# A change to a kernel

A Trainium2 kernel in Tile for eight cores. Each change is traced through the code before it is run; then its result is given, and at the end why.

## The inputs

From the reference program:

~~~python
D_MODEL = 2048
BATCH = 1
SEQ = 256
DEPTH = 1
D_SSM = 1024
SSM_GROUP = 16
N_SSM_GROUPS = D_SSM // SSM_GROUP
SSM_STATE = 64
DT_MIN = 1e-3
DT_MAX = 1e-1
N_HEADS = 8
HEAD_DIM = 128
D_ATT = N_HEADS * HEAD_DIM
Q_BLOCK = 128
N_BRANCHES = 2
D_IN_PROJ = D_SSM + 3 * D_ATT + N_BRANCHES * D_MODEL
N_EXPERT_GROUPS = 4
EXPERTS_PER_GROUP = 8
N_EXPERTS = N_EXPERT_GROUPS * EXPERTS_PER_GROUP
TOP_K_IN_GROUP = 2
D_FF_EXPERT = 512
EPS = 1e-6
kernel_name = "hybrid_s5_stickbreaking_hmoe_block"
~~~

The reference program's inputs, by name, type and shape, before any split over the cores:

~~~text
x: bfloat16 [1, 256, 2048]
attn_norm_g: bfloat16 [1, 2048]
w_in: bfloat16 [1, 2048, 8192]
lambda_re: bfloat16 [1, 64, 64]
lambda_im: bfloat16 [1, 64, 64]
log_dt: bfloat16 [1, 64]
ssm_b_re: bfloat16 [1, 64, 64, 16]
ssm_b_im: bfloat16 [1, 64, 64, 16]
ssm_c_re: bfloat16 [1, 64, 16, 64]
ssm_c_im: bfloat16 [1, 64, 16, 64]
ssm_d: bfloat16 [1, 1024]
w_glu: bfloat16 [1, 1024, 1024]
q_norm_g: bfloat16 [1, 128]
k_norm_g: bfloat16 [1, 128]
w_branch_ssm: bfloat16 [1, 1024, 2048]
w_branch_att: bfloat16 [1, 1024, 2048]
w_out: bfloat16 [1, 2048, 2048]
ffn_norm_g: bfloat16 [1, 2048]
router_group_w: bfloat16 [1, 2048, 4]
router_group_b: bfloat16 [1, 4]
router_expert_w: bfloat16 [1, 2048, 32]
router_expert_b: bfloat16 [1, 32]
expert_w_gate: bfloat16 [1, 32, 2048, 512]
expert_w_up: bfloat16 [1, 32, 2048, 512]
expert_w_down: bfloat16 [1, 32, 512, 2048]
~~~

## The kernel

This version passes the check below. Lines that stand in the diff are not repeated here, as marked.

~~~python
from concourse import mybir
import concourse.bass as bass
from concourse.kernels.custom_comms.mesh import tile_mesh_allgather_device, tile_mesh_alltoall_device
ACT = mybir.ActivationFunctionType
ALU = mybir.AluOpType
AX = mybir.AxisListType
f32, bf, f16 = mybir.dt.float32, mybir.dt.bfloat16, mybir.dt.float16
u32 = mybir.dt.uint32
G8 = [list(range(8))]
C8 = ("core_a", "core_b", "hbm")
EPS = 1e-6
MAGIC = 12582912.0
TWO_PI = 6.283185
CAP = 64
DEPTH = 4
def input_shard_spec():
    return {
        "lambda_re": (None, C8, None), "lambda_im": (None, C8, None), "log_dt": (None, C8),
        "ssm_b_re": (None, C8, None, None), "ssm_b_im": (None, C8, None, None),
        "ssm_c_re": (None, C8, None, None), "ssm_c_im": (None, C8, None, None),
        "ssm_d": (None, C8), "w_glu": (None, None, C8),
        "w_branch_ssm": (None, None, C8), "w_branch_att": (None, None, C8), "w_out": (None, None, C8),
        "router_group_w": (None, C8, None), "router_expert_w": (None, C8, None),
        "expert_w_gate": (None, C8, None, None), "expert_w_up": (None, C8, None, None),
        "expert_w_down": (None, C8, None, None),
    }
def kernel(tc, ins, outs):
    with tc.manual_schedule():
        body(tc, ins, outs)
def body(tc, ins, outs):
# ... lines 31 to 46 stand in the diff
    def tt(o, a, b, op, eng=None):
# ... lines 48 to 60 stand in the diff
        if len(flight) >= DEPTH:
            tc.add_manual_dep(i.ins, flight[-DEPTH].ins.name, SYNC, reason="depth")
        flight.append(i)
        return i
    def small(name, shape, src, eng=P):
# ... lines 66 to 87 stand in the diff
        tl = tile(name, [128, 16, w], bf, tag)
        for h in range(2):
            src = w_in[1024 * h:1024 * h + 1024, bass.ds(pid * w + base, w)]
            big(out=tl[:, 8 * h:8 * h + 8, :], in_=src.rearrange("(j p) c -> p j c", p=128))
        return tl
    wu = load_win("wu", 0, 128)
    wq = load_win("wq", 1024, 128)
    wk = load_win("wk", 2048, 128)
    wv = load_win("wv", 3072, 128)
    def rowload(name, src, kt, w, step, tag=None):
        tl = tile(name, [128, kt, w], bf, tag)
        s_ = src.rearrange("(j p) c -> p j c", p=128)
# ... lines 100 to 107 stand in the diff
    wo = rowload("wo", ins["w_out"][0], 16, 256, 4)
    GU = ("expert_w_gate", "expert_w_up")
    def load_gu(e, tags):
        per = 32 // len(tags)
        got = []
        for n, tg_ in enumerate(tags):
            c, k0 = divmod(n * per, 16)
            tl = tile(f"gu{e}_{n}", [128, per, 512], bf, tg_)
            src = ins[GU[c]][0, e].rearrange("(j p) c -> p j c", p=128)
            for h in range(0, per, 2):
                big(out=tl[:, h:h + 2, :], in_=src[:, k0 + h:k0 + h + 2, :])
# ... lines 119 to 139 stand in the diff
    onesf = tile("onesf", [128, 128])
    P.memset(onesf[:], 1.0)
    def t4(name):
        return tile(name, [128, 4])
    lr, li, dt, a0, mag, fr, frt = (t4(n) for n in ("lr", "li", "dt", "a0", "mag", "fr", "frt"))
    V.tensor_copy(out=lr[:], in_=lrb[:])
    V.tensor_copy(out=li[:], in_=lib[:])
    S.activation(out=dt[:], in_=ldt_b[:], func=ACT.Exp)
    tt(a0[:], lr[:], dt[:], ALU.mult)
    S.activation(out=mag[:], in_=a0[:], func=ACT.Exp)
    V.scalar_tensor_tensor(out=fr[:], in0=li[:], scalar=1.0 / 6.283185307179586, in1=dt[:], op0=ALU.mult, op1=ALU.mult)
    def wrap(dst, src, tmp):
        V.tensor_scalar(out=tmp, in0=src, scalar1=MAGIC, scalar2=None, op0=ALU.add)
        V.tensor_scalar(out=tmp, in0=tmp, scalar1=MAGIC, scalar2=None, op0=ALU.subtract)
        V.tensor_tensor(out=dst, in0=src, in1=tmp, op=ALU.subtract)
    wrap(fr[:], fr[:], frt[:])
    sc1 = tile("sc1", [128, 2, 4])
    den, t1, t2, cr, ci, ar, ai = (t4(n) for n in ("den", "t1", "t2", "cr", "ci", "ar", "ai"))
    fa = t4("fa")
    S.activation(out=fa[:], in_=fr[:], func=ACT.Abs)
    S.activation(out=sc1[:, 0, :], in_=fr[:], func=ACT.Sin, scale=TWO_PI)
    S.activation(out=sc1[:, 1, :], in_=fa[:], func=ACT.Sin, scale=-TWO_PI, bias=hpi[:])
    tt(t1[:], lr[:], lr[:], ALU.mult, P)
    tt(t2[:], li[:], li[:], ALU.mult, P)
    tt(den[:], t1[:], t2[:], ALU.add, P)
    V.reciprocal(out=den[:], in_=den[:])
    tt(ar[:], mag[:], sc1[:, 1, :], ALU.mult, P)
    P.tensor_scalar(out=ar[:], in0=ar[:], scalar1=1.0, scalar2=None, op0=ALU.subtract)
    tt(ai[:], mag[:], sc1[:, 0, :], ALU.mult, P)
    tt(t1[:], ar[:], lr[:], ALU.mult, P)
    tt(t2[:], ai[:], li[:], ALU.mult, P)
    tt(cr[:], t1[:], t2[:], ALU.add, P)
    tt(cr[:], cr[:], den[:], ALU.mult, P)
    tt(t1[:], ai[:], lr[:], ALU.mult, P)
    tt(t2[:], ar[:], li[:], ALU.mult, P)
    tt(ci[:], t1[:], t2[:], ALU.subtract, P)
    tt(ci[:], ci[:], den[:], ALU.mult, P)
    ph, pht = tile("ph", [128, 4, 256]), tile("pht", [128, 4, 256])
    SN, CS = tile("SN", [128, 4, 256]), tile("CS", [128, 4, 256])
    def phases():
        for j in range(4):
            V.tensor_scalar(out=ph[:, j, :], in0=io[:], scalar1=fr[:, j:j + 1], scalar2=None, op0=ALU.mult)
        wrap(ph[:], ph[:], pht[:])
    def sincos():
# ... lines 184 to 227 stand in the diff
            V.tensor_scalar(out=hT[:, kt, :], in0=src, scalar1=g1[:, kt:kt + 1], scalar2=None, op0=ALU.mult)
        else:
            S.activation(out=hT[:, kt, :], in_=src, func=ACT.Copy, scale=g1[:, kt:kt + 1])
    def hl(kt, eng=None):
        if eng is P:
            hm = tile(f"hm{kt}", [128, 256], f32, ("tga", "tgs")[kt % 2])
            S.activation(out=hm[:], in_=pxt[kt // 4][:, kt % 4, :], func=ACT.Copy, scale=g1[:, kt:kt + 1])
            tt(hL[:, kt, :], hm[:], hT[:, kt, :], ALU.subtract, P)
            return
        V.scalar_tensor_tensor(out=hL[:, kt, :], in0=pxt[kt // 4][:, kt % 4, :], scalar=g1[:, kt:kt + 1],
                                        in1=hT[:, kt, :], op0=ALU.mult, op1=ALU.subtract)
    ssq, rstd = tile("ssq", [128, 2]), tile("rstd", [128, 2])
    sqj = tile("sqj", [128, 2048], bf, "zGt")
    phases()
    for kt in range(0, 16, 2):
        ht(kt, False)
    sincos()
# ... lines 245 to 251 stand in the diff
    V.scalar_tensor_tensor(out=sqk[:], in0=xt[0][:], scalar=1.0, in1=xt[0][:], op0=ALU.mult, op1=ALU.mult,
                           accum_out=ssq[:, 0:1])
    def inv_rms(dst, src, n):
        V.tensor_scalar(out=dst, in0=src, scalar1=1.0 / n, scalar2=EPS, op0=ALU.mult, op1=ALU.add)
        S.activation(out=dst, in_=dst, func=ACT.Ln)
# ... lines 257 to 284 stand in the diff
        csb = CS[:, j:j + 1, :].to_broadcast([128, 2, 256])
        snb = SN[:, j:j + 1, :].to_broadcast([128, 2, 256])
        pbu = pbus[j]
        tt(m1[:], pbu[:], csb, ALU.mult)
        tt(m2[:], pbu[:], snb, ALU.mult)
        tt(m1[:, 0, :], m1[:, 0, :], m2[:, 1, :], ALU.add)
        tt(m1[:, 1, :], m1[:, 1, :], m2[:, 0, :], ALU.subtract)
# ... lines 292 to 349 stand in the diff
        for i in range(2):
            S.activation(out=sc3[:], in_=pqs[t][:, i, :], func=ACT.Square, scale=rstd[:, t:t + 1],
                         accum_out=ssk[:, 2 * t + i:2 * t + i + 1])
        S.activation(out=vt[:, t, 0, :], in_=pqs[t][:, 2, :], func=ACT.Copy, scale=rstd[:, t:t + 1])
    inv_rms(tot[:], ssk[:], 128.0)
# ... lines 355 to 363 stand in the diff
            T.transpose(pt[:, 128 * t:128 * t + 128], qn[:], idf[:])
        hi_ = tile(f"qh{i}", [128, 256], f16)
        lo_ = tile(f"ql{i}", [128, 256], bf)
# ... lines 367 to 380 stand in the diff
    S.activation(out=ab[:], in_=pz[:], func=ACT.Abs)
    S.activation(out=ab[:], in_=ab[:], func=ACT.Exp, scale=-1.0)
    S.activation(out=ln[:], in_=ab[:], func=ACT.Ln, bias=1.0)
    S.activation(out=zf[:], in_=yT[:], func=ACT.Gelu_apprx_tanh)
# ... lines 385 to 397 stand in the diff
    spm = tile("spm", [128, 384], f32, "ab")
    tt(spm[:], sp[:], mask[:], ALU.mult)
    V.tensor_copy(out=sph[:], in_=spm[:])
    tt(spl[:], spm[:], sph[:], ALU.subtract)
    V.scalar_tensor_tensor(out=lw[:], in0=pz[:], scalar=0.0, in1=ln[:], op0=ALU.min, op1=ALU.subtract)
# ... lines 403 to 409 stand in the diff
        T.matmul(ptl[:, 128:256], lhsT=onesb[:], rhs=s_[:, 256:384], start=False, stop=n == 1)
    for n, s_ in enumerate((sph, spl)):
        T.matmul(ptl[:, 256:384], lhsT=lo_tri[:], rhs=s_[:, 256:384], start=n == 0, stop=n == 1)
    tt(lw[:], lw[:], ptl[:], ALU.subtract)
    we = tile("we", [128, 384], f32, "ln")
# ... lines 415 to 429 stand in the diff
    th = tile("th", [128, 256], f32, "uT")
    S.activation(out=th[:], in_=pgl[:], func=ACT.Tanh, scale=0.5)
    ysh = tile("ysh", [128, 256], f16)
    V.scalar_tensor_tensor(out=ysh[:], in0=th[:], scalar=1.0, in1=zf[:], op0=ALU.add, op1=ALU.mult)
    ysG = tile("ysG", [128, 8, 256], f16, "xa1")
    allgather(ysG[:], ysh[:], "R p f -> S p R f", "ys")
    allgather(yaG[:], yah[:], "R p f -> S p R f", "ya")
    tg = {}
    for nm in "as":
        t_ = tile(f"tg{nm}", [128, 2, 256])
# ... lines 440 to 455 stand in the diff
    P.tensor_scalar(out=rio[:], in0=io[:, 0:4], scalar1=-1.0, scalar2=8.0, op0=ALU.mult, op1=ALU.add)
    P.tensor_copy(out=ow[:], in_=io[:, bass.ds(pvp * 4, 4)])
    rbf = f4("rbf", rbb)
    g2o = f4("g2o", g2o_b)
# ... lines 460 to 470 stand in the diff
    xoT = tile("xoT", [128, 2, 256], f32, "p2", 2)
# ... lines 472 to 478 stand in the diff
    ma, ms = tile("ma", [128, 2, 256], f32, "m1", 2), tile("ms", [128, 2, 256], f32, "m2", 2)
# ... lines 480 to 497 stand in the diff
    for t in range(2):
        for i in range(2):
            T.matmul(pl[:, t, 0:36], lhsT=x1T[:, i, 128 * t:128 * t + 128], rhs=rwg[:, i, :], start=i == 0, stop=i == 1)
    for t in range(2):
        for i in range(2):
            T.matmul(pl[:, t, 36:37], lhsT=x1s[:, i, 128 * t:128 * t + 128], rhs=onesf[:, 0:1], start=i == 0, stop=i == 1)
    lg = tile("lg", [128, 2, 37])
    lgc = V.tensor_copy(out=lg[:], in_=pl[:, :, 0:37])
    lgG = tile("lgG", [128, 8, 74], f32, "tgs")
    allgather(lgG[:], lg[:].rearrange("p t c -> p (t c)"), "R p f -> S p R f", "lg")
# ... lines 508 to 519 stand in the diff
    V.tensor_reduce(out=ls[:].rearrange("p t c -> p (t c)"), in_=lgG[:].rearrange("p r f -> p f r"), axis=AX.X, op=ALU.add)
    r2 = rt("r2", [128, 2])
# ... lines 522 to 528 stand in the diff
    gd = rt("gd", [128, 2, 4])
    tt(gd[:], gl, gmx[:].unsqueeze(2).to_broadcast([128, 2, 4]), ALU.subtract)
    gn = rt("gn", [128, 2, 4])
    S.activation(out=gn[:], in_=gd[:], func=ACT.Exp)
    pri = rt("pri", [128, 2, 4])
    V.scalar_tensor_tensor(out=pri[:], in0=gd[:], scalar=0.0, in1=rio[:].unsqueeze(1).to_broadcast([128, 2, 4]),
                           op0=ALU.is_ge, op1=ALU.mult)
    pmx = rt("pmx", [128, 2])
    V.tensor_reduce(out=pmx[:], in_=pri[:], axis=AX.X, op=ALU.max)
    tt(pri[:], pri[:], pmx[:].unsqueeze(2).to_broadcast([128, 2, 4]), ALU.subtract)
    EL = rt("EL", [128, 2, 4, 8])
    V.scalar_tensor_tensor(out=EL[:], in0=pri[:].unsqueeze(3).to_broadcast([128, 2, 4, 8]), scalar=1e30,
                           in1=L[:, :, 4:36].rearrange("p t (g e) -> p t g e", g=4), op0=ALU.mult, op1=ALU.add)
    mx = rt("mx", [128, 2, 8])
    mi = rt("mi", [128, 2, 8], u32)
    mif = rt("mif", [128, 2, 2])
    for t in range(2):
        V.max(out=mx[:, t, :], in_=EL[:, t].rearrange("p g e -> p (g e)"))
# ... lines 547 to 553 stand in the diff
    tt(o1[:], owb, mif[:, :, 0:1].to_broadcast([128, 2, 4]), ALU.is_equal)
# ... lines 555 to 566 stand in the diff
    for t in range(2):
        v4 = lambda a: a[:, t, :].rearrange("p (e c) -> p e c", e=4)
# ... lines 569 to 578 stand in the diff
                         start=t == 0, stop=t == 1)
            kt = 2 * kp + i
            if i == 0:
                S.activation(out=XT(kt), in_=pg[:, i, :], func=ACT.Copy, scale=g2[:, kt:kt + 1])
            else:
                V.tensor_scalar(out=XT(kt), in0=pg[:, i, :], scalar1=g2[:, kt:kt + 1], scalar2=None, op0=ALU.mult)
    md = rt("md", [128, 2])
    gtop = rt("gtop", [128, 2])
    V.tensor_reduce(out=gtop[:], in_=gn[:], axis=AX.X, op=ALU.add)
    tt(md[:], mx[:, :, 1], mx[:, :, 0], ALU.subtract)
    e1 = rt("e1", [128, 2])
    e2 = rt("e2", [128, 2])
    S.activation(out=e2[:], in_=md[:], func=ACT.Exp)
    V.scalar_tensor_tensor(out=e1[:], in0=e2[:], scalar=1.0, in1=gtop[:], op0=ALU.add, op1=ALU.mult)
    V.reciprocal(out=e1[:], in_=e1[:])
    tt(e2[:], e2[:], e1[:], ALU.mult)
    cw = rt("cw", [128, 2, 4])
    for t in range(2):
        v4 = lambda a: a[:, t, :].rearrange("p (e c) -> p e c", e=4)
        V.tensor_scalar(out=cw[:, t, :], in0=o1[:, t, :], scalar1=e1[:, t:t + 1], scalar2=None, op0=ALU.mult)
# ... lines 599 to 612 stand in the diff
                    T.matmul(ph_[:, ft, c, :], lhsT=gu[e](c, kt)[:, 128 * ft:128 * ft + 128], rhs=XT(kt)[:, 64 * e:64 * e + 64],
                             start=kt == 0, stop=kt == 15)
        sg = cst.tile([128, 4, 64], f32, name="sg", tag="mask")
        S.activation(out=sg[:], in_=ph_[:, :, 0, :], func=ACT.Silu)
# ... lines 617 to 646 stand in the diff
                    T.matmul(pd[64 * ee:64 * ee + 64, :], lhsT=hid[e][:, ft, :], rhs=wdc[dc][e][:, ft, :],
                             start=ft == 0, stop=ft == 3)
            if pr == 0:
                S.copy(out=oc[:, pr, :], in_=pd[:])
            else:
# ... lines 652 to 658 stand in the diff
            i_ = psc[:].rearrange("p (s f) -> p s f", s=8)
            if t == 0:
                S.copy(out=o_, in_=i_)
            else:
                V.tensor_copy(out=o_, in_=i_)
        rv = tB[:, 0:1024].rearrange("p (a b) -> p a b", a=8)
        tile_mesh_alltoall_device(tc, rv, part, replica_groups=G8, stream=f"a2a{dc}")
        sm = cst.tile([128, 2, 64], f32, name="sm")
        V.tensor_reduce(out=sm[:].rearrange("p t f -> p (t f)"), in_=rv.rearrange("p r f -> p f r"), axis=AX.X, op=ALU.add)
        yo = cst.tile([128, 2, 64], bf, name="yo", bufs=2)
        xf = X1[:].rearrange("p r f -> p (r f)")
        for t in range(2):
            off = (pv // 4) * 512 + (pv % 4) * 64 + (1024 * dc + 256 * t)
            tt(yo[:, t, :], sm[:, t, :], xf[:, bass.ds(off, 64)], ALU.add)
        fin = tB[:, 1024:2048].rearrange("p (t r f) -> p t r f", t=2, r=8)
# ... lines 674 to 679 stand in the diff
~~~

## The check

Each version is built for the chip and then run in the instruction-level simulator with its race detector on. The run must end, and the outputs must be finite and agree with the reference within bounds. A version can fail by a data race, a semaphore race, a deadlock, NaN or inf, wrong values, a read of memory that it has not written, or a refusal by the build. The simulator fills memory that was never written with NaN and refuses most reads of bytes that still belong to an earlier tile. Tile gives a tile its slot at its first write; tiles of one tag take their slots in the order in which the code first writes them, while other ready work may be reordered; a deadlock over slots is found when the kernel is built. The race detector takes semaphore waits and drains, with what follows from them, as order. Queue order serves between TensorE's matmuls and transposes, except in the row-tile case below; on another engine it does not order a compute instruction's write after an earlier compute instruction's read, whatever the distance. It also counts as data races, when nothing orders them, two engines on one PSUM bank and 32-partition quadrant, reads included; two matmuls from different row tiles of one tiling mode into one bank and quadrant; and two Pool instructions in which different Q7 cores both read or both write the same 16 partitions, the cores being counted from each operand's start partition. A wait on an engine's compute instruction covers its earlier compute instructions. Most reads of SBUF or PSUM bytes last written under another tensor's name are refused, padding included.

## Change 1, to the kernel above

~~~diff
--- before.py
+++ after.py
@@ -31,16 +31,14 @@
     nc = tc.nc
     V, S, T, P, Q = nc.vector, nc.scalar, nc.tensor, nc.gpsimd, nc.sync
     out = outs[0]
+    ROW = COL = lambda j: {}
     SYNC = mybir.DependencyInfo(mybir.DependencyClass.Sync, mybir.DependencyReason.DATA)
     def allgather(dst, src, pat, stream):
         tile_mesh_allgather_device(tc, dst, src, pat, replica_groups=G8, stream=stream)
     cst = tc.alloc_tile_pool(name="cst", bufs=1)
-    psum = tc.alloc_tile_pool(name="ps", bufs=6, space=bass.MemoryType.PSUM)
-    pst = tc.alloc_tile_pool(name="pst", bufs=2, space=bass.MemoryType.PSUM)
-    def mm(name, shape=(128, 512), dt=f32):
-        return psum.tile(list(shape), dt, name=name, tag="mm")
-    def tr(name, shape=(128, 512), dt=f32):
-        return pst.tile(list(shape), dt, name=name, tag="tr")
+    psum = tc.alloc_tile_pool(name="ps", bufs=1, space=bass.MemoryType.PSUM)
+    def bank(k, name, shape=(128, 512), dt=f32):
+        return psum.tile(list(shape), dt, name=name, tag=f"b{k}")
     def tile(name, shape, dt_=f32, tag=None, bufs=None):
         kw = {} if bufs is None else {"bufs": bufs}
         return cst.tile(list(shape), dt_, name=name, tag=tag or name, **kw)
@@ -48,13 +46,13 @@
         (eng or V).tensor_tensor(out=o, in0=a, in1=b, op=op)
     dmy = tile("dmy", [128, 512], bf)
     V.memset(dmy[:], 0.0)
-    def warm(n, after=None, name="w"):
-        pw = tr(f"warm{name}")
+    def warm(n, bk, after=None, name="w"):
+        pw = bank(bk, f"warm{name}")
         for _ in range(n):
             i = T.matmul(pw[:], lhsT=dmy[:, 0:128], rhs=dmy[:], start=True, stop=True)
             if after is not None:
                 tc.add_manual_dep(i.ins, after.ins.name, SYNC, reason="warm")
-    warm(7, name="0")
+    warm(9, 6, name="0")
     flight = []
     def big(**kw):
         i = Q.dma_start(**kw)
@@ -66,22 +64,26 @@
         b = tile(name + "_b", shape, bf)
         eng.dma_start(out=b[:], in_=src)
         return b
+    S.preload_act_table_set("natural_log_exp_and_others")
+    io = tile("io", [128, 256])
+    P.iota(io[:], pattern=[[1, 256]], base=0, channel_multiplier=0, allow_small_or_imprecise_dtypes=True)
+    ip = tile("ip", [128, 1])
+    P.iota(ip[:], pattern=[[0, 1]], base=0, channel_multiplier=1, allow_small_or_imprecise_dtypes=True)
     lrb = small("lr", [128, 4], ins["lambda_re"][0].rearrange("(j g) p -> (g p) j", g=2), eng=S)
     lib = small("li", [128, 4], ins["lambda_im"][0].rearrange("(j g) p -> (g p) j", g=2), eng=S)
     ldt_b = tile("ldt_b", [128, 4], bf)
     for g in range(2):
-        S.dma_start(out=ldt_b[64 * g:64 * g + 64, :],
+        P.dma_start(out=ldt_b[64 * g:64 * g + 64, :],
                     in_=ins["log_dt"][0].rearrange("(j g) -> g j", g=2)[g].partition_broadcast(64))
     xt = [tile(f"x{t}", [128, 2048], bf, f"xa{t}") for t in range(2)]
     for h in range(2):
         for t in range(2):
             Q.dma_start(out=xt[t][:, 1024 * h:1024 * h + 1024], in_=ins["x"][0, 128 * t:128 * t + 128, 1024 * h:1024 * h + 1024])
     g1b = small("g1", [16, 128], ins["attn_norm_g"][0].rearrange("(j p) -> j p", p=128), eng=S)
-    bre = small("bre", [128, 4, 16], ins["ssm_b_re"][0].rearrange("(j g) p h -> (g p) j h", g=2), eng=S)
-    bim = small("bim", [128, 4, 16], ins["ssm_b_im"][0].rearrange("(j g) p h -> (g p) j h", g=2), eng=S)
-    cre = small("cre", [128, 64], ins["ssm_c_re"][0].rearrange("g h p -> (g h) p"), eng=S)
-    cim = small("cim", [128, 64], ins["ssm_c_im"][0].rearrange("g h p -> (g h) p"), eng=S)
-    S.preload_act_table_set("natural_log_exp_and_others")
+    cre = small("cre", [128, 64], ins["ssm_c_re"][0].rearrange("g h p -> (g h) p"))
+    cim = small("cim", [128, 64], ins["ssm_c_im"][0].rearrange("g h p -> (g h) p"))
+    bre = small("bre", [128, 4, 16], ins["ssm_b_re"][0].rearrange("(j g) p h -> (g p) j h", g=2))
+    bim = small("bim", [128, 4, 16], ins["ssm_b_im"][0].rearrange("(j g) p h -> (g p) j h", g=2))
     pid = nc.sync.partition_id()
     w_in = ins["w_in"][0]
     def load_win(name, base, w, tag=None):
@@ -100,8 +102,20 @@
         for h in range(0, kt, step):
             big(out=tl[:, h:h + step, :], in_=s_[:, h:h + step, :])
         return tl
+    gqb = small("gq", [128, 1], ins["q_norm_g"][0].unsqueeze(1), eng=Q)
+    gkb = small("gk", [128, 1], ins["k_norm_g"][0].unsqueeze(1), eng=Q)
+    dskb = small("dsk", [128, 1], ins["ssm_d"][0].unsqueeze(1), eng=Q)
+    wga = load_win("wga", 6144, 256)
     wgs = load_win("wgs", 4096, 256)
-    wga = load_win("wga", 6144, 256)
+    rwb, rbb = tile("rwb", [128, 2, 36], bf), tile("rbb", [128, 36], bf)
+    xo = tile("xo", [128, 2, 256], bf)
+    Q.dma_start(out=xo[:], in_=ins["x"][0][:, bass.ds(pid * 256, 256)].rearrange("(t p) c -> p t c", p=128))
+    g2b = small("g2", [16, 128], ins["ffn_norm_g"][0].rearrange("(j p) -> j p", p=128), eng=Q)
+    g2o_b = small("g2o", [128, 2], ins["ffn_norm_g"][0, bass.ds(pid * 256, 256)].rearrange("(j p) -> p j", p=128), eng=Q)
+    Q.dma_start(out=rwb[:, :, 0:4], in_=ins["router_group_w"][0].rearrange("(j p) c -> p j c", p=128))
+    Q.dma_start(out=rwb[:, :, 4:36], in_=ins["router_expert_w"][0].rearrange("(j p) c -> p j c", p=128))
+    Q.dma_start(out=rbb[:, 0:4], in_=ins["router_group_b"][0].partition_broadcast(128))
+    Q.dma_start(out=rbb[:, 4:36], in_=ins["router_expert_b"][0].partition_broadcast(128))
     wglu = rowload("wglu", ins["w_glu"][0], 8, 128, 8)
     wba = rowload("wba", ins["w_branch_att"][0], 8, 256, 4)
     wbs = rowload("wbs", ins["w_branch_ssm"][0], 8, 256, 4)
@@ -119,21 +133,21 @@
             got.append(tl)
         return lambda c, kt: got[(c * 16 + kt) // per][:, (c * 16 + kt) % per, :]
     gu = [load_gu(0, [f"E0{n}" for n in range(8)])]
-    io = tile("io", [128, 256])
-    P.iota(io[:], pattern=[[1, 256]], base=0, channel_multiplier=0, allow_small_or_imprecise_dtypes=True)
-    ip = tile("ip", [128, 1])
-    P.iota(ip[:], pattern=[[0, 1]], base=0, channel_multiplier=1, allow_small_or_imprecise_dtypes=True)
     idf = tile("idf", [128, 128])
     V.tensor_scalar(out=idf[:], in0=io[:, 0:128], scalar1=ip[:], scalar2=None, op0=ALU.is_equal)
     idb = tile("idb", [128, 128], bf)
     V.tensor_copy(out=idb[:], in_=idf[:])
     hpi = tile("hpi", [128, 1])
     V.memset(hpi[:], 1.5707963)
-    gm, gm2 = tile("gm", [128, 8]), tile("gm2", [128, 8])
-    P.tensor_scalar(out=gm2[:], in0=io[:, 0:8], scalar1=16.0, scalar2=ip[:], op0=ALU.mult, op1=ALU.subtract)
-    P.tensor_scalar(out=gm[:], in0=gm2[:], scalar1=0.0, scalar2=None, op0=ALU.is_le)
-    P.tensor_scalar(out=gm2[:], in0=gm2[:], scalar1=-16.0, scalar2=None, op0=ALU.is_gt)
-    tt(gm[:], gm[:], gm2[:], ALU.mult, P)
+    pm2, gi = tile("pm2", [128, 2]), tile("gi", [128, 8])
+    P.tensor_scalar(out=gi[:], in0=io[:, 0:8], scalar1=16.0, scalar2=ip[:], op0=ALU.mult, op1=ALU.subtract)
+    P.tensor_scalar(out=gi[:], in0=gi[:], scalar1=0.0, scalar2=None, op0=ALU.is_le)
+    alt = tile("alt", [128, 4, 2])
+    P.memset(alt[:, :, 0:1], 1.0)
+    P.memset(alt[:, :, 1:2], -1.0)
+    tt(gi[:], gi[:], alt[:].rearrange("p a b -> p (a b)"), ALU.mult, P)
+    V.tensor_reduce(out=pm2[:, 0:1], in_=gi[:], axis=AX.X, op=ALU.add)
+    P.tensor_scalar(out=pm2[:, 1:2], in0=pm2[:, 0:1], scalar1=-1.0, scalar2=1.0, op0=ALU.mult, op1=ALU.add)
     sm2 = tile("sm2", [128, 2])
     P.tensor_scalar(out=sm2[:, 1:2], in0=ip[:], scalar1=64.0, scalar2=None, op0=ALU.is_ge)
     P.tensor_scalar(out=sm2[:, 0:1], in0=ip[:], scalar1=64.0, scalar2=None, op0=ALU.is_lt)
@@ -184,44 +198,46 @@
         S.activation(out=SN[:], in_=ph[:], func=ACT.Sin, scale=TWO_PI)
         S.activation(out=pht[:], in_=ph[:], func=ACT.Abs)
         S.activation(out=CS[:], in_=pht[:], func=ACT.Sin, scale=-TWO_PI, bias=hpi[:])
-    BC = tile("BC", [128, 5, 4, 128], f32, "bc")
+    BT, CT = tile("BT", [128, 2, 128]), tile("CT", [128, 3, 128], bf)
     bb1, bb2 = tile("bb1", [128, 4, 16]), tile("bb2", [128, 4, 16])
-    blks = []
-    for nm, c_ in (("r", cre), ("i", cim)):
-        blk = tile(f"cblk{nm}", [128, 8, 64], f32, "m2", 2)
-        tt(blk[:], c_[:].unsqueeze(1).to_broadcast([128, 8, 64]), gm[:].unsqueeze(2).to_broadcast([128, 8, 64]), ALU.mult, P)
-        blks.append(blk[:].rearrange("p (j g) c -> p j (g c)", g=2))
-    for nm, (x1, y1, x2, y2, op) in {"r": (bre, cr, bim, ci, ALU.subtract), "i": (bim, cr, bre, ci, ALU.add)}.items():
-        blk = tile(f"blk{nm}", [128, 640], f32, "m1", 2)
-        P.memset(blk[:], 0.0)
+    cblk = tile("cblk", [128, 2, 2, 64], bf)
+    for n, c_ in enumerate((cre, cim)):
+        for g in range(2):
+            P.tensor_scalar(out=cblk[:, n, g, :], in0=c_[:], scalar1=pm2[:, g:g + 1], scalar2=None, op0=ALU.mult)
+    bblk = tile("bblk", [128, 2, 4, 2, 16])
+    for n, (x1, y1, x2, y2, op) in enumerate(((bre, cr, bim, ci, ALU.subtract), (bim, cr, bre, ci, ALU.add))):
         tt(bb1[:], x1[:], y1[:].unsqueeze(2).to_broadcast([128, 4, 16]), ALU.mult, P)
         tt(bb2[:], x2[:], y2[:].unsqueeze(2).to_broadcast([128, 4, 16]), ALU.mult, P)
         tt(bb1[:], bb1[:], bb2[:], op, P)
-        diagv = blk[:].rearrange("p (j c) -> p j c", c=160)[:, :, 0:32].rearrange("p j (g h) -> p j g h", g=2)
         for g in range(2):
-            P.tensor_scalar(out=diagv[:, :, g, :], in0=bb1[:], scalar1=sm2[:, g:g + 1], scalar2=None, op0=ALU.mult)
-        blks.append(blk[:, 0:512].rearrange("p (j c) -> p j c", c=128))
-    def flip(n, outs_):
-        pt = tr(f"flip{n}", (128, 4, 128))
-        for j in range(4):
-            T.transpose(pt[:, j, :], blks[n][:, j, :], idf[:])
-        for slot, sgn in outs_:
-            S.mul(out=BC[:, slot], in_=pt[:], mul=sgn)
-    CrP, CrM, CiM, BTr, BTi = (BC[:, i] for i in range(5))
+            P.tensor_scalar(out=bblk[:, n, :, g, :], in0=bb1[:], scalar1=sm2[:, g:g + 1], scalar2=None, op0=ALU.mult)
+    def flip_b():
+        pt = bank(7, "flipb", (128, 2, 128))
+        for n in range(2):
+            T.transpose(pt[:, n, :], bblk[:, n].rearrange("p j g h -> p (j g h)"), idf[:])
+        S.copy(out=BT[:], in_=pt[:])
+    def flip_c():
+        pt = bank(6, "flipc", (128, 2, 128), bf)
+        for n in range(2):
+            T.transpose(pt[:, n, :], cblk[:, n].rearrange("p g c -> p (g c)"), idb[:])
+        S.copy(out=CT[:, 0, :], in_=pt[:, 0, :])
+        S.mul(out=CT[:, 1:3, :], in_=pt[:], mul=-1.0)
+    CrP, CrM, CiM = (CT[:, i, :] for i in range(3))
     g1 = tile("g1", [128, 16])
-    pg1 = tr("pg1", (128, 16), bf)
-    T.transpose(pg1[:], g1b[:], idb[0:16, 0:16])
-    V.tensor_copy(out=g1[:], in_=pg1[:])
+    pg1 = bank(7, "pg1", (128, 16), bf)
     hT = tile("hT", [128, 16, 256], f16, "hx0")
     hL = tile("hL", [128, 16, 256], bf, "hx1")
     pxt = []
     for b in range(4):
-        pt = mm(f"xtr{b}", (128, 4, 256), bf)
+        pt = bank(b, f"xtr{b}", (128, 4, 256), bf)
         pxt.append(pt)
         for k in range(4):
             kt = 4 * b + k
             for t in range(2):
                 T.transpose(pt[:, k, 128 * t:128 * t + 128], xt[t][:, 128 * kt:128 * kt + 128], idb[:])
+        if b == 0:
+            T.transpose(pg1[:], g1b[:], idb[0:16, 0:16])
+            V.tensor_copy(out=g1[:], in_=pg1[:])
     def ht(kt, on_v):
         src = pxt[kt // 4][:, kt % 4, :]
         if on_v:
@@ -245,7 +261,7 @@
     S.activation(out=sqj[:], in_=xt[1][:], func=ACT.Square, accum_out=ssq[:, 1:2])
     for kt in range(1, 16, 2):
         ht(kt, True)
-    pu = mm("pu", (128, 256))
+    pu = bank(4, "pu", (128, 256))
     for kt in range(16):
         T.matmul(pu[:], lhsT=wu[:, kt, :], rhs=hT[:, kt, :], start=kt == 0, stop=kt == 15)
     sqk = tile("sqk", [128, 2048], bf, "E17")
@@ -257,28 +273,39 @@
         S.activation(out=dst, in_=dst, func=ACT.Exp, scale=-0.5)
     S.preload_act_table_set("natural_log_exp_and_others")
     inv_rms(rstd[:], ssq[:], 2048.0)
-    hl(0), hl(1), hl(2), hl(3)
+    for kt in range(9):
+        hl(kt)
     diag = tile("diag", [128, 2, 128], f32, "yT")
     for t in range(2):
         V.tensor_scalar(out=diag[:, t, :], in0=idf[:], scalar1=rstd[:, t:t + 1], scalar2=None, op0=ALU.mult)
-    for n, o_ in ((2, ((3, 1.0),)), (3, ((4, 1.0),))):
-        flip(n, o_)
-    pb = tr("rbp", (128, 256))
+    flip_c()
+    flip_b()
+    pb = bank(5, "rbp", (128, 256))
     T.matmul(pb[:], lhsT=onesf[:], rhs=diag[:].rearrange("p t c -> p (t c)"), start=True, stop=True)
     RB = tile("RB", [128, 256])
     S.copy(out=RB[:], in_=pb[:])
     uT = tile("uT", [128, 256])
     tt(uT[:], pu[:], RB[:], ALU.mult)
-    for n, o_ in ((0, ((0, 1.0), (1, -1.0))), (1, ((2, -1.0),))):
-        flip(n, o_)
-    for kt in range(4, 7):
+    def later_consts():
+        lo_tri = tile("lo_tri", [128, 128], bf)
+        P.tensor_scalar(out=lo_tri[:], in0=io[:, 0:128], scalar1=ip[:], scalar2=None, op0=ALU.is_lt)
+        onesb = tile("onesb", [128, 128], bf)
+        P.memset(onesb[:], 1.0)
+        mask = tile("mask", [128, 384])
+        P.memset(mask[:, 128:256], 1.0)
+        for c0 in (0, 256):
+            P.tensor_scalar(out=mask[:, c0:c0 + 128], in0=io[:, 0:128], scalar1=ip[:], scalar2=None, op0=ALU.is_gt)
+        return lo_tri, onesb, mask
+    lo_tri, onesb, mask = later_consts()
+    for kt in range(9, 12):
         hl(kt, P)
-    py = mm("py", (128, 256))
+    py = bank(5, "py", (128, 256))
     pbus, sw = {}, {}
     def ssm_bu(j):
-        pbus[j] = mm(f"pbu{j}", (128, 2, 256))
-        for c, B in enumerate((BTr, BTi)):
-            T.matmul(pbus[j][:, c, :], lhsT=B[:, j, :], rhs=uT[:], start=True, stop=True)
+        pbus[j] = bank((6, 7, 0, 1)[j], f"pbu{j}", (128, 2, 256))
+        r = slice(32 * j, 32 * j + 32)
+        for c in range(2):
+            T.matmul(pbus[j][:, c, :], lhsT=BT[r, c, :], rhs=uT[r, :], start=True, stop=True, **ROW(j))
     def ssm_scan(j):
         m1 = tile(f"m1_{j}", [128, 2, 256], f32, "m1", 2)
         m2 = tile(f"m2_{j}", [128, 2, 256], f32, "m2", 2)
@@ -292,58 +319,57 @@
         for c in range(2):
             V.tensor_tensor_scan(out=m2[:, c, :], data0=mag[:, j:j + 1].to_broadcast([128, 256]), data1=m1[:, c, :],
                                  initial=0.0, op0=ALU.mult, op1=ALU.add)
-        p2 = tile(f"p2_{j}", [128, 2, 256], f32, "p2", 2)
-        e1 = V if j == 3 else P
-        tt(m1[:], m2[:], csb, ALU.mult, P)
-        tt(p2[:], m2[:], snb, ALU.mult, e1)
-        sw[j] = (m1, p2)
+        p1 = tile(f"p1_{j}", [128, 2, 256], f16, "p1", 2)
+        p2 = tile(f"p2_{j}", [128, 2, 256], f16, "p2", 2)
+        tt(p1[:], m2[:], csb, ALU.mult, P)
+        tt(p2[:], m2[:], snb, ALU.mult, V if j == 3 else P)
+        sw[j] = (p1, p2)
     def ssm_out(j):
         p1, p2 = sw[j]
         for n, (l, r) in enumerate(((CrP, p1[:, 0, :]), (CiM, p1[:, 1, :]), (CrM, p2[:, 1, :]), (CiM, p2[:, 0, :]))):
-            T.matmul(py[:], lhsT=l[:, j, :], rhs=r, start=(j == 0 and n == 0), stop=(j == 3 and n == 3))
+            T.matmul(py[32 * j:32 * j + 32, :], lhsT=l[:, 32 * j:32 * j + 32], rhs=r, start=n == 0, stop=n == 3, **COL(j))
     tot, ssk = tile("tot", [128, 4]), tile("ssk", [128, 4])
     pqs = [None, None]
-    def proj(t, i):
+    def proj(t, i, lo):
+        if i == 0 and not lo:
+            pqs[t] = bank((4, 2)[t], f"pq{t}", (128, 3, 128))
+        w, h = (wq, wk, wv)[i], (hT, hL)[lo]
+        for kt in range(16):
+            T.matmul(pqs[t][:, i, :], lhsT=h[:, kt, 128 * t:128 * t + 128], rhs=w[:, kt, :],
+                     start=(i == 0 and kt == 0 and not lo), stop=(i == 2 and kt == 15 and lo == 1))
+    pgs = {}
+    def gate(nm, w, bk, i):
         if i == 0:
-            pqs[t] = mm(f"pq{t}", (128, 3, 128))
-        w = (wq, wk, wv)[i]
-        for hi, h in enumerate((hT, hL)):
-            for kt in range(16):
-                T.matmul(pqs[t][:, i, :], lhsT=h[:, kt, 128 * t:128 * t + 128], rhs=w[:, kt, :],
-                         start=(kt == 0 and hi == 0), stop=(kt == 15 and hi == 1))
-    ssm_bu(0)
+            pgs[nm] = bank(bk, f"pg{nm}", (128, 2, 256))
+        for kt in range(16):
+            T.matmul(pgs[nm][:, i, :], lhsT=w[:, kt, 128 * i:128 * i + 128], rhs=hT[:, kt, :], start=kt == 0, stop=kt == 15)
+    for j in range(4):
+        ssm_bu(j)
+    gu.append(load_gu(1, ("pht", "wu") + tuple(f"E1{n}" for n in range(2, 8))))
     ssm_scan(0)
-    for kt in range(7, 16):
+    for i in range(3):
+        proj(0, i, 0)
+    ssm_scan(1)
+    for kt in range(12, 16):
         hl(kt)
-    ssm_bu(1)
-    gu.append(load_gu(1, ("pht", "wu") + tuple(f"E1{n}" for n in range(2, 8))))
-    ssm_scan(1)
+    ssm_out(0)
     for i in range(3):
-        proj(0, i)
-    ssm_bu(2)
-    ssm_out(0)
+        proj(0, i, 1)
     ssm_scan(2)
     for i in range(3):
-        proj(1, i)
-    ssm_bu(3)
+        proj(1, i, 0)
+        proj(1, i, 1)
     ssm_out(1)
-    lo_tri = tile("lo_tri", [128, 128], bf)
-    P.tensor_scalar(out=lo_tri[:], in0=io[:, 0:128], scalar1=ip[:], scalar2=None, op0=ALU.is_lt)
-    onesb = tile("onesb", [128, 128], bf)
-    P.memset(onesb[:], 1.0)
-    mask = tile("mask", [128, 384])
-    P.memset(mask[:, 128:256], 1.0)
-    for c0 in (0, 256):
-        P.tensor_scalar(out=mask[:, c0:c0 + 128], in0=io[:, 0:128], scalar1=ip[:], scalar2=None, op0=ALU.is_gt)
     def f4(name, src, eng=P):
         t_ = tile(name, src.shape)
         eng.tensor_copy(out=t_[:], in_=src[:])
         return t_
-    dsk = f4("dsk", small("dsk", [128, 1], ins["ssm_d"][0].unsqueeze(1)))
-    gq = f4("gq", small("gq", [128, 1], ins["q_norm_g"][0].unsqueeze(1)))
-    gk = f4("gk", small("gk", [128, 1], ins["k_norm_g"][0].unsqueeze(1)))
+    dsk, gq, gk = f4("dsk", dskb), f4("gq", gqb), f4("gk", gkb)
     P.tensor_scalar(out=gq[:], in0=gq[:], scalar1=128.0 ** -0.5, scalar2=None, op0=ALU.mult)
     ssm_scan(3)
+    gate("a", wga, 3, 0)
+    ssm_out(2)
+    gate("a", wga, 3, 1)
     vt = tile("vt", [128, 2, 2, 128], f16)
     sc3 = tile("sc3", [128, 128], f32, "sc3")
     for t in range(2):
@@ -355,9 +381,10 @@
     for t in range(2):
         V.tensor_scalar(out=tot[:, 2 * t:2 * t + 2], in0=tot[:, 2 * t:2 * t + 2], scalar1=rstd[:, t:t + 1],
                         scalar2=None, op0=ALU.mult)
+    ssm_out(3)
     qkT = []
     for i, g in ((0, gq), (1, gk)):
-        pt = tr(f"qkt{i}", (128, 256))
+        pt = bank((6, 7)[i], f"qkt{i}", (128, 256))
         for t in range(2):
             qn = tile(f"qn{i}{t}", [128, 128], f32, "qn", 2)
             S.activation(out=qn[:], in_=pqs[t][:, i, :], func=ACT.Copy, scale=tot[:, 2 * t + i:2 * t + i + 1])
@@ -367,14 +394,12 @@
         S.activation(out=hi_[:], in_=pt[:], func=ACT.Copy, scale=g[:])
         V.scalar_tensor_tensor(out=lo_[:], in0=pt[:], scalar=g[:], in1=hi_[:], op0=ALU.mult, op1=ALU.subtract)
         qkT.append((hi_, lo_))
-    ssm_out(2)
     (qh, ql), (kh, kl) = qkT
-    pz = mm("pz", (128, 384))
+    pz = bank(0, "pz", (128, 384))
     for kb, (c0, q0) in enumerate(((0, 0), (256, 128))):
         nq = 256 - q0
         for n, (l, r) in enumerate(((kh, qh), (kh, ql), (kl, qh))):
             T.matmul(pz[:, c0:c0 + nq], lhsT=l[:, 128 * kb:128 * kb + 128], rhs=r[:, q0:256], start=n == 0, stop=n == 2)
-    ssm_out(3)
     yT, zf, zh = tile("yT", [128, 256], f32, "yT"), tile("zf", [128, 256]), tile("zh", [128, 256], f16)
     V.scalar_tensor_tensor(out=yT[:], in0=uT[:], scalar=dsk[:], in1=py[:], op0=ALU.mult, op1=ALU.add)
     ab, ln = tile("ab", [128, 384]), tile("ln", [128, 384])
@@ -385,13 +410,6 @@
     V.tensor_copy(out=zh[:], in_=zf[:])
     zG = tile("zG", [128, 8, 256], f16, "zGt")
     allgather(zG[:], zh[:], "R p f -> S p R f", "z")
-    pgs = {}
-    def gate(nm, w):
-        pgs[nm] = mm(f"pg{nm}", (128, 2, 256))
-        for i in range(2):
-            for kt in range(16):
-                T.matmul(pgs[nm][:, i, :], lhsT=w[:, kt, 128 * i:128 * i + 128], rhs=hT[:, kt, :], start=kt == 0, stop=kt == 15)
-    gate("a", wga)
     sp, lw = tile("sp", [128, 384]), tile("lw", [128, 384])
     V.scalar_tensor_tensor(out=sp[:], in0=pz[:], scalar=0.0, in1=ln[:], op0=ALU.max, op1=ALU.add)
     sph, spl = tile("sph", [128, 384], bf), tile("spl", [128, 384], bf)
@@ -403,7 +421,8 @@
     for t in range(2):
         V.scalar_tensor_tensor(out=vt[:, t, 1, :], in0=pqs[t][:, 2, :], scalar=rstd[:, t:t + 1], in1=vt[:, t, 0, :],
                                op0=ALU.mult, op1=ALU.subtract)
-    ptl = mm("ptl", (128, 384))
+    gate("s", wgs, 1, 0)
+    ptl = bank(6, "ptl", (128, 384))
     for n, s_ in enumerate((sph, spl)):
         T.matmul(ptl[:, 0:256], lhsT=lo_tri[:], rhs=s_[:, 0:256], start=n == 0, stop=False)
     for n, s_ in enumerate((sph, spl)):
@@ -415,15 +434,15 @@
     S.activation(out=we[:], in_=lw[:], func=ACT.Exp)
     wT = tile("wT", [128, 384], f16)
     tt(wT[:], we[:], mask[:], ALU.mult)
-    gate("s", wgs)
-    pa = mm("pa", (128, 256))
+    pgl = bank(5, "pgl", (128, 256))
+    for kt in range(8):
+        T.matmul(pgl[:], lhsT=wglu[:, kt, :], rhs=zG[:, kt, :], start=kt == 0, stop=kt == 7)
+    pa = bank(7, "pa", (128, 256))
     for n in range(2):
         T.matmul(pa[:], lhsT=vt[:, 0, n, :], rhs=wT[:, 0:256], start=n == 0, stop=False)
     for n in range(2):
         T.matmul(pa[:, 128:256], lhsT=vt[:, 1, n, :], rhs=wT[:, 256:384], start=False, stop=n == 1)
-    pgl = mm("pgl", (128, 256))
-    for kt in range(8):
-        T.matmul(pgl[:], lhsT=wglu[:, kt, :], rhs=zG[:, kt, :], start=kt == 0, stop=kt == 7)
+    gate("s", wgs, 1, 1)
     yah = tile("yah", [128, 256], f16)
     V.tensor_copy(out=yah[:], in_=pa[:])
     yaG = tile("yaG", [128, 8, 256], f16, "ph")
@@ -440,16 +459,7 @@
         tt(t_[:], pgs[nm][:], RB[:].unsqueeze(1).to_broadcast([128, 2, 256]), ALU.mult)
         S.activation(out=t_[:], in_=t_[:], func=ACT.Tanh, scale=0.5)
         tg[nm] = t_
-    rwb, rbb = tile("rwb", [128, 2, 36], bf), tile("rbb", [128, 36], bf)
-    xo = tile("xo", [128, 2, 256], bf, "spl")
     pvp = nc.gpsimd.partition_id()
-    P.dma_start(out=xo[:], in_=ins["x"][0][:, bass.ds(pvp * 256, 256)].rearrange("(t p) c -> p t c", p=128))
-    g2b = small("g2", [16, 128], ins["ffn_norm_g"][0].rearrange("(j p) -> j p", p=128))
-    g2o_b = small("g2o", [128, 2], ins["ffn_norm_g"][0, bass.ds(pvp * 256, 256)].rearrange("(j p) -> p j", p=128))
-    P.dma_start(out=rwb[:, :, 0:4], in_=ins["router_group_w"][0].rearrange("(j p) c -> p j c", p=128))
-    P.dma_start(out=rwb[:, :, 4:36], in_=ins["router_expert_w"][0].rearrange("(j p) c -> p j c", p=128))
-    P.dma_start(out=rbb[:, 0:4], in_=ins["router_group_b"][0].partition_broadcast(128))
-    P.dma_start(out=rbb[:, 4:36], in_=ins["router_expert_b"][0].partition_broadcast(128))
     up_tri = tile("up_tri", [128, 128], bf)
     P.tensor_scalar(out=up_tri[:], in0=io[:, 0:128], scalar1=ip[:], scalar2=None, op0=ALU.is_gt)
     rio, ow = tile("rio", [128, 4]), tile("ow", [128, 4])
@@ -460,11 +470,11 @@
     rwg = tile("rwg", [128, 2, 36])
     for i in range(2):
         P.tensor_scalar(out=rwg[:, i, :], in0=rwb[:, i, :], scalar1=g2o[:, i:i + 1], scalar2=None, op0=ALU.mult)
-    pxo = tr("pxo", (128, 2, 256), bf)
+    pxo = bank(6, "pxo", (128, 2, 256), bf)
     for i in range(2):
         for t in range(2):
             T.transpose(pxo[:, i, 128 * t:128 * t + 128], xo[:, t, 128 * i:128 * i + 128], idb[:])
-    pg2 = tr("pg2", (128, 16), bf)
+    pg2 = bank(5, "pg2", (128, 16), bf)
     T.transpose(pg2[:], g2b[:], idb[0:16, 0:16])
     g2 = tile("g2", [128, 16])
     V.tensor_copy(out=g2[:], in_=pg2[:])
@@ -472,7 +482,7 @@
     S.copy(out=xoT[:], in_=pxo[:])
     pbr = {}
     for nm, w, gG in (("s", wbs, ysG), ("a", wba, yaG)):
-        pbr[nm] = mm(f"pbr{nm}", (128, 2, 256))
+        pbr[nm] = bank({"s": 0, "a": 4}[nm], f"pbr{nm}", (128, 2, 256))
         for i in range(2):
             for kt in range(8):
                 T.matmul(pbr[nm][:, i, :], lhsT=w[:, kt, 128 * i:128 * i + 128], rhs=gG[:, kt, :], start=kt == 0, stop=kt == 7)
@@ -480,18 +490,19 @@
     V.scalar_tensor_tensor(out=ms[:], in0=tg["s"][:], scalar=1.0, in1=pbr["s"][:], op0=ALU.add, op1=ALU.mult)
     V.scalar_tensor_tensor(out=ma[:], in0=tg["a"][:], scalar=1.0, in1=pbr["a"][:], op0=ALU.add, op1=ALU.mult)
     mh = tile("mh", [128, 2, 256], f16, "yT")
-    V.scalar_tensor_tensor(out=mh[:], in0=ms[:], scalar=0.5, in1=ma[:], op0=ALU.mult, op1=ALU.add)
+    mhc = V.scalar_tensor_tensor(out=mh[:], in0=ms[:], scalar=0.5, in1=ma[:], op0=ALU.mult, op1=ALU.add)
+    warm(14, 5, after=mhc, name="m")
     mG = tile("mG", [128, 8, 512], f16, "hx0")
     allgather(mG[:], mh[:].rearrange("p i t -> p (i t)"), "R p f -> S p R f", "m")
-    po = mm("po", (128, 2, 256))
+    po = bank(2, "po", (128, 2, 256))
     for i in range(2):
         for kt in range(16):
             T.matmul(po[:, i, :], lhsT=wo[:, kt, 128 * i:128 * i + 128],
                      rhs=mG[:, kt // 2, 256 * (kt % 2):256 * (kt % 2) + 256], start=kt == 0, stop=kt == 15)
     x1T = tile("x1T", [128, 2, 256], f32, "m2", 2)
     x1s = tile("x1s", [128, 2, 256], f32, "m1", 2)
-    pl = tr("pl", (128, 2, 64))
-    px1 = tr("px1", (128, 2, 256))
+    pl = bank(6, "pl", (128, 2, 64))
+    px1 = bank(7, "px1", (128, 2, 256))
     for i in range(2):
         V.scalar_tensor_tensor(out=x1T[:, i, :], in0=po[:, i, :], scalar=0.5, in1=xoT[:, i, :], op0=ALU.mult, op1=ALU.add)
         S.activation(out=x1s[:, i, :], in_=x1T[:, i, :], func=ACT.Square)
@@ -508,12 +519,12 @@
     for t in range(2):
         for i in range(2):
             T.transpose(px1[:, t, 128 * i:128 * i + 128], x1T[:, i, 128 * t:128 * t + 128], idf[:])
-    warm(10, after=lgc, name="1")
+    warm(10, 5, after=lgc, name="1")
     x1h = tile("x1h", [128, 2, 256], f16, "RB")
     S.copy(out=x1h[:], in_=px1[:])
-    X1 = tile("X1", [128, 8, 512], f16, "bc")
+    X1 = tile("X1", [128, 8, 512], f16, "wo")
     allgather(X1[:], x1h[:].rearrange("p t c -> p (t c)"), "R p f -> S p R f", "x1")
-    gu.append(load_gu(2, ("zGt", "xa1", "xa0", "SN", "CS", "wq", "wk", "wv")))
+    gu.append(load_gu(2, ("xa0", "wq", "wk", "wv", "SN", "CS", "zGt", "xa1")))
     gu.append(load_gu(3, ("hx1", "wgs", "wga", "hx0")))
     rt = tile
     ls = rt("ls", [128, 2, 37])
@@ -522,7 +533,8 @@
     inv_rms(r2[:], ls[:, :, 36], 2048.0)
     L = rt("L", [128, 2, 36])
     for t in range(2):
-        V.scalar_tensor_tensor(out=L[:, t, :], in0=ls[:, t, 0:36], scalar=r2[:, t:t + 1], in1=rbf[:], op0=ALU.mult, op1=ALU.add)
+        Lc = V.scalar_tensor_tensor(out=L[:, t, :], in0=ls[:, t, 0:36], scalar=r2[:, t:t + 1], in1=rbf[:], op0=ALU.mult, op1=ALU.add)
+    warm(6, 5, after=Lc, name="3")
     gl = L[:, :, 0:4]
     gmx = rt("gmx", [128, 2])
     V.tensor_reduce(out=gmx[:], in_=gl, axis=AX.X, op=ALU.max)
@@ -547,7 +559,7 @@
     for t in range(2):
         V.max_index(out=mi[:, t, :], in_max=mx[:, t, :], in_values=EL[:, t].rearrange("p g e -> p (g e)"))
     elc = V.tensor_copy(out=mif[:], in_=mi[:, :, 0:2])
-    warm(6, after=elc, name="2")
+    warm(3, 5, after=elc, name="2")
     o1 = rt("o1", [128, 2, 4])
     o2 = rt("o2", [128, 2, 4])
     owb = ow[:].unsqueeze(1).to_broadcast([128, 2, 4])
@@ -555,12 +567,13 @@
     tt(o2[:], owb, mif[:, :, 1:2].to_broadcast([128, 2, 4]), ALU.is_equal)
     selb = rt("selb", [128, 2, 4], bf)
     tt(selb[:], o1[:], o2[:], ALU.add)
-    pp = tr("pp", (128, 2, 4))
+    pp = bank(6, "pp", (128, 2, 4))
     T.matmul(pp[:, 0, :], lhsT=up_tri[:], rhs=selb[:, 0, :], start=True, stop=True)
     T.matmul(pp[:, 1, :], lhsT=onesb[:], rhs=selb[:, 0, :], start=True, stop=False)
     T.matmul(pp[:, 1, :], lhsT=up_tri[:], rhs=selb[:, 1, :], start=False, stop=True)
     pm = rt("pm", [128, 2, 4])
-    V.scalar_tensor_tensor(out=pm[:], in0=pp[:], scalar=1.0, in1=selb[:], op0=ALU.add, op1=ALU.mult)
+    pmc = V.scalar_tensor_tensor(out=pm[:], in0=pp[:], scalar=1.0, in1=selb[:], op0=ALU.add, op1=ALU.mult)
+    warm(3, 5, after=pmc, name="4")
     Sg = rt("Sg", [128, 2, 256], f16, "ab")
     Sc = rt("Sc", [128, 2, 256], bf, "ln")
     So = rt("So", [128, 2, 256], bf, "sp")
@@ -569,10 +582,10 @@
         tt(v4(So), io[:, 1:65].unsqueeze(1).to_broadcast([128, 4, 64]), pm[:, t, :].unsqueeze(2).to_broadcast([128, 4, 64]), ALU.is_equal)
         V.tensor_scalar(out=Sg[:, t, :], in0=So[:, t, :], scalar1=r2[:, t:t + 1], scalar2=None, op0=ALU.mult)
     XTs = [cst.tile([128, 4, 256], bf, name=f"XT{n}", tag=tg_, bufs=b_)
-           for n, (tg_, b_) in enumerate((("p2", 2), ("p2", 2), ("tga", 1), ("m2", 2)))]
+           for n, (tg_, b_) in enumerate((("m1", 2), ("m2", 2), ("tga", 1), ("ph", 1)))]
     XT = lambda kt: XTs[kt // 4][:, kt % 4, :]
     for kp in range(8):
-        pg = mm(f"pga{kp}", (128, 2, 256))
+        pg = bank((0, 1, 2, 3, 4, 7)[kp % 6], f"pga{kp}", (128, 2, 256))
         for i in range(2):
             for t in range(2):
                 T.matmul(pg[:, i, :], lhsT=X1[:, kp, 256 * t + 128 * i:256 * t + 128 * i + 128], rhs=Sg[:, t, :],
@@ -599,14 +612,14 @@
         V.scalar_tensor_tensor(out=cw[:, t, :], in0=o2[:, t, :], scalar=e2[:, t:t + 1], in1=cw[:, t, :], op0=ALU.mult, op1=ALU.add)
         tt(v4(Sc), v4(So), cw[:, t, :].unsqueeze(2).to_broadcast([128, 4, 64]), ALU.mult)
     PT = cst.tile([128, 2, 256], bf, name="PT", tag="lw")
-    ppt = tr("ppt", (128, 2, 256), bf)
+    ppt = bank(6, "ppt", (128, 2, 256), bf)
     for pr in range(2):
         for t in range(2):
             T.transpose(ppt[:, pr, 128 * t:128 * t + 128], Sc[:, t, 128 * pr:128 * pr + 128], idb[:])
     V.tensor_copy(out=PT[:], in_=ppt[:])
     hid = []
     for e in range(4):
-        ph_ = mm(f"ph{e}", (128, 4, 2, 64))
+        ph_ = bank(e, f"ph{e}", (128, 4, 2, 64))
         for ft in range(4):
             for c in range(2):
                 for kt in range(16):
@@ -617,30 +630,25 @@
         hd = cst.tile([128, 4, 64], bf, name=f"hid{e}", tag=("qh0", "ql0", "qh1", "ql1")[e])
         tt(hd[:], sg[:], ph_[:, :, 1, :], ALU.mult)
         hid.append(hd)
-    DT = (("wo", "wo", "wba", "wbs"), ("E00", "E01", "E02", "E03"), ("E04", "E05", "E06", "E07"), ("pht", "wu", "E12", "E13"))
+    DT = (("E00", "E01", "wba", "wbs"), ("E02", "E03", "E04", "E05"), ("E06", "E07", "pht", "wu"), ("E12", "E13", "E14", "E15"))
     wdc = []
     for dc in range(4):
         got = []
         for e in range(4):
-            if DT[dc][e] == "wo":
-                if e == 0:
-                    both = cst.tile([128, 2, 4, 512], bf, name="wdw", tag="wo")
-                tl = both[:, e]
-            else:
-                tl = cst.tile([128, 4, 512], bf, name=f"wd{dc}{e}", tag=DT[dc][e])[:]
+            tl = cst.tile([128, 4, 512], bf, name=f"wd{dc}{e}", tag=DT[dc][e])[:]
             src = ins["expert_w_down"][0, e].rearrange("(j p) c -> p j c", p=128)[:, :, 512 * dc:512 * dc + 512]
             for h in range(0, 4, 2):
                 big(out=tl[:, h:h + 2, :], in_=src[:, h:h + 2, :])
             got.append(tl)
         wdc.append(got)
     pv = nc.vector.partition_id()
-    TA, TB = ("E14", "E15", "E16", "E17"), ("xa0", "xa1", "zGt", "SN")
+    TA, TB = ("E16", "E17", "xa0", "xa1"), ("zGt", "wq", "wk", "wv")
     for dc in range(4):
         tA = cst.tile([128, 2048], bf, name=f"tA{dc}", tag=TA[dc])
         tB = cst.tile([128, 2048], bf, name=f"tB{dc}", tag=TB[dc])
         oc = tA[:, 0:1024].rearrange("p (a b) -> p a b", a=2)
         for pr in range(2):
-            pd = mm(f"pd{dc}{pr}")
+            pd = bank(4 + pr, f"pd{dc}{pr}")
             for ee in range(2):
                 e = 2 * pr + ee
                 for ft in range(4):
@@ -652,7 +660,7 @@
                 V.tensor_copy(out=oc[:, pr, :], in_=pd[:])
         part = tA[:, 1024:2048].rearrange("p (a b) -> p a b", a=8)
         for t in range(2):
-            psc = mm(f"psc{dc}{t}")
+            psc = bank(6 + t, f"psc{dc}{t}")
             for pr in range(2):
                 T.matmul(psc[:], lhsT=PT[:, pr, 128 * t:128 * t + 128], rhs=oc[:, pr, :], start=pr == 0, stop=pr == 1)
             o_ = part[:, :, 64 * t:64 * t + 64]
@@ -674,6 +682,5 @@
         allgather(fin, yo[:], "R p t f -> S p t R f", f"fin{dc}")
         Q.dma_start(out=out[0][:, 512 * dc:512 * dc + 512].rearrange("(t p) c -> p t c", p=128),
                     in_=fin.rearrange("p t r f -> p t (r f)"))
-    pst.release()
     psum.release()
     cst.release()
~~~

### Trace

1. Hunks in order.
- Head: `ROW = COL = lambda j: {}`; two PSUM pools become one, `bufs=1`, tags b0..b7.
- `warm` takes a bank. Small loads change queue; `io`, `ip` and the table preload move up.
- `gqb`, `gkb`, `dskb`, `xo`, `g2b`, `g2o_b` and the router loads go to Q.
- `gm` gives way to `pm2`, `gi`, `alt`. `BC` (10240 B) gives way to `BT`, `CT`, `bblk`, `cblk`.
- `xtr`, `pu`, `rbp`, `py` and `pbu` get fixed banks.
- `ssm_bu` contracts 32 rows; `ssm_out` writes 32 partitions; `p1` is new, f16.
- `proj` is split into hi and lo; `gate` is split by `i`; the order is new.
- Tail: `X1` takes tag wo; new tags in `gu[2]`, `XTs`, `DT`, `TA`, `TB`; more warms.

2. PSUM space. Eight tags with one buffer each make 8 × 2 KiB = 16 KiB. `xtr` is 4·256·2 = 2048 B, `pq` 3·128·4 = 1536 B, `ph_` 4·2·64·4 = 2048 B. Every tile fits one bank, and the pool exactly fills PSUM.

3. Can one-buffer banks deadlock? By first writes:
- b0: xtr0, pbu2, pz, pbrs, pga0, pga6, ph0. The last readers of xtr0 are `hl(0)`..`hl(3)`, issued before `ssm_bu(2)`; pbu2 is read in `ssm_scan(2)`, before pz.
- b1: xtr1, pbu3, pgs, pga1. `hl(4)`..`hl(7)` come before pbu3, and `ssm_scan(3)` before `gate("s", wgs, 1, 0)`.
- b2: xtr2, pq1, po. `hl(8)` and `hl(9..11, P)` precede `proj(1, 0, 0)`.
- b3: xtr3, gate a. `hl(12..15)` stand before `gate("a", wga, 3, 0)`.
- b4: pu, pq0, pbra. `uT` reads pu first.
- b5: rbp, py, pgl, pg2, warms, pd. `RB` and `yT` are read in time.
- b6: warm0, flipc, pbu0, qkt0, ptl, pxo, pl, pp, ppt. b7: pg1, flipb, pbu1, qkt1, pa, px1.

Each old tile's readers are printed ahead of the next tile's first write, so no cycle is visible.

4. Does the mask arithmetic still give the right groups? At partition p, `gi` counts i with 16i ≤ p, which is floor(p/16)+1 ones. With signs +,−, the sum is 1 for even p//16 and 0 for odd. p = 0 gives 1, p = 20 gives 1−1 = 0, p = 127 gives 0. So `pm2[:,0]` marks g = 0 and `pm2[:,1] = 1 − pm2[:,0]` marks g = 1. This matches `(g h)` in `cre`.

5. C flip. `cblk[:, n]` is 128 × (g c); its transpose has rows (g, state) and columns 32j+16g+h. `CT[:,0]` is +Cr, and `CT[:, 1:3]` is −Cr, −Ci. `CrP, CrM, CiM` read slots 0, 1, 2 with the same signs as before. The transpose output is bf, like its input. ScalarE reads bf16 PSUM legally.

6. B flip. `bblk[:, n]` is (g p) × (j g h); the transpose puts block j at rows 32j..32j+31. `BT[r, c, :]` is 32 × 128 and `uT[r, :]` is 32 × 256, giving 128 × 256. The other groups' products were zeros before, so the values agree.

7. Do four row tiles meet in one bank? j = 0, 1, 2, 3 use banks 6, 7, 0, 1. Both `c` of one j share a row tile. Between flipc (full array) and pbu0 in b6 stand ScalarE's copies, whose slot release orders them. No row-tile collision follows.

8. `ssm_out(j)` writes `py[32 * j:32 * j + 32, :]`, `start=n == 0`. By the Trainium skill's PSUM page, a first matmul clears bits per bank and quadrant. The four groups sit in quadrants 0..3, so none clears another. K is 128, so only the column tile varies.

9. `proj` sets `start` only at `i == 0 and kt == 0 and not lo`. That clears all columns of the bank; i = 1 and i = 2 find clear bits and overwrite, and the lo pass accumulates. Both call orders begin with `(t, 0, 0)`. `gate` starts `i = 1` only after group 0 is complete.

10. SBUF reuse. `p1` and `p2` have two buffers: p1_2 needs `ssm_out(0)`, issued before `ssm_scan(2)`; p1_3 needs `ssm_out(1)`, before `ssm_scan(3)`. `X1` is 8192 B in wo's 8192 B, after `po` has read it. `XTs` are 2048 B each, in m1, m2, tga and in ph's 4096 B. `DT` names no tag that `TA` or `TB` names, and wo is gone from it. Space shrinks by `BC`, and the additions are a few KiB.

11. New names. `gqb`, `gkb`, `dskb` are loaded before `f4` reads them; `rwb`, `rbb`, `xo`, `g2b` before `rwg`, `rbf`, `pxo`, `pg2`. `pid` is Q's and is made before the Q loads that use it; `pvp` remains for `ow`.

12. Operand positions of the new matmuls. The tensor-engine page allows positions 0/32/64/96, matching the start partitions. `**ROW(j)` and `**COL(j)` expand to nothing, so the call itself must derive the position. For j = 0, 1, 2 the starts are 0, 32, 64. For j = 3, `BT[96:128]`, `uT[96:128]` and `py[96:128]` start at 96. The passing kernel's only partial tile is `pd[64 * ee:...]`, starts 0 and 64, so nothing printed shows a derived position of 96.

13. Is 96 derived? The hardware rule permits it when it is stated. The helpers take `j`, the very argument that would state it, yet return an empty dict. The Trainium skill does not say whether the builder infers it. The page does call quadrant 3 of the weight bus table "not supported", so the last quadrant is where a default is least safe.

14. Weighing. Banks, flags, tags, values and order close on printed lines. One place stays unsupported: matmuls at partition 96 with no position given. If refused, it is refused at build, on every schedule and before any run, first in `ssm_bu(3)`. The forecast leans to a build refusal there, with a pass the next likeliest.

Verdict before the run: the build refuses it (chance of passing: 40 in 100).

### Result

The version passed the check.

## Why change 1 passed

A near version deadlocked:

~~~text
concourse.bass_interp.DeadlockException: Deadlock detected!
Tile wd00_1842 (needed by I-1843, InstDMACopy from kernel.py::58) is waiting for a slot of tag 'E00' of pool 'cst' (bufs=1); all of that tag's slots are held by gu0_0_193.
Tile tB0_1893 (needed by I-1924, InstRemoteDMABroadcastHostgenTriggerAnt from custom_comms/mesh.py::135) is waiting for a slot of tag 'zGt' of pool 'cst' (bufs=1); all of that tag's slots are held by gu2_6_1136.
Tile XT3_1229 (needed by I-1275, InstActivation from kernel.py::595) is waiting for a slot of tag 'SN' of pool 'cst' (bufs=1); all of that tag's slots are held by gu2_4_1130.
[cut]
~~~

From that version to this one:

~~~diff
--- before.py
+++ after.py
@@ -337,5 +337,5 @@
         for kt in range(16):
             T.matmul(pqs[t][:, i, :], lhsT=h[:, kt, 128 * t:128 * t + 128], rhs=w[:, kt, :],
-                     start=(kt == 0 and not lo), stop=(kt == 15 and lo == 1))
+                     start=(i == 0 and kt == 0 and not lo), stop=(i == 2 and kt == 15 and lo == 1))
     pgs = {}
     def gate(nm, w, bk, i):
@@ -583,5 +583,5 @@
         V.tensor_scalar(out=Sg[:, t, :], in0=So[:, t, :], scalar1=r2[:, t:t + 1], scalar2=None, op0=ALU.mult)
     XTs = [cst.tile([128, 4, 256], bf, name=f"XT{n}", tag=tg_, bufs=b_)
-           for n, (tg_, b_) in enumerate((("m1", 2), ("m2", 2), ("tga", 1), ("SN", 1)))]
+           for n, (tg_, b_) in enumerate((("m1", 2), ("m2", 2), ("tga", 1), ("ph", 1)))]
     XT = lambda kt: XTs[kt // 4][:, kt % 4, :]
     for kp in range(8):
~~~

The place most likely to break was the slot of `XT3`, and the near version broke there. In it `XT3` used tag `SN`, whose one slot the message says `gu2_4_1130` holds. In `load_gu(2, ("xa0", "wq", "wk", "wv", "SN", "CS", "zGt", "xa1"))` index 4 is `SN`, so that tile is a piece of expert 2's weights, first written before `XT3`. It is freed only after expert 2's matmuls, and those read `XT(kt)`, which includes `XT3`: a cycle.

The other two lines follow from it: `gu0_0` in `E00` waits for expert 0's matmuls and `gu2_6` in `zGt` (index 6) for expert 2's, and both need `XT3`.

The diff's other hunk changes only the `start` and `stop` of `proj`, which is the subject of step 9; it moves no tile and does not bear on this deadlock. In this version the line is `("tga", 1), ("ph", 1)`. Tag `ph` held the phase tile, then `yaG`, whose last reader is the matmul loop of `pbr["a"]`, before `X1` is gathered. No `gu` tile, `DT`, `TA` or `TB` names `ph` (`pht` is another tag), so `XT3` gets its slot without waiting on any expert. That a tile waits while an earlier tile holds its tag's only slot is what the message says; that the slot is freed after the holder's last access is Tile's rule. The starting kernel had its `XTs` on `p2`, `p2`, `tga`, `m2`, none a weight tag.

On a chip. No chip run of this version is shown, and a pass in the simulator leaves that open.

The trace in hindsight. Steps 12 and 13 went wrong. They took the empty `ROW = COL = lambda j: {}` as a missing position and assumed that a start at partition 96 might not be derived. The Trainium skill's tensor-engine page says the tile position must match the operands' start partitions, at 0, 32, 64 or 96, and that the output's start partition is the column tile. `BT[r, c, :]`, `uT[r, :]` and `py[32 * j:32 * j + 32, :]` state those starts themselves. The "not supported" remark in step 13 concerns the `xbus_sel` table, not a tile at partition 96. Step 12 also called `pd` the only partial tile, though the transposes of `g1b` and `g2b` with `idb[0:16, 0:16]` contract 16 partitions, from partition 0.

Step 10 gave the size of `ph` but never listed its holders, `ph`, `yaG` and `XT3`, nor the readers that free them. That list, set beside the tags of `load_gu(2, ...)`, is what tells this version from a deadlock. Step 3 stopped short on several banks, leaving out for instance `pga7` and `ph1` in b1. Step 14 carried the doubt of steps 12 and 13 into the verdict, and it counted banks and tags as closed although steps 3 and 10 had not closed them.

To carry over. When a change moves a tile to another tag of a one-buffer pool, list that tag's earlier holder and its last access, and check that this access does not need the new tile, either itself or through work that it depends on or that is written ahead of it on its engine under the manual schedule.
